# A change to a kernel

A Trainium2 kernel in raw Bass. Each change is traced through the code before it is run; then its result is given, and at the end why.

## The inputs

From the reference program:

~~~python
D_MODEL = 1024
BATCH = 1
SEQ = 1024
DEPTH = 1
DEC_BATCH = 8
DEC_SEQ = 4
PAST_LEN = 1024
PAGE_SIZE = 128
HEAD_DIM = 64
N_HEADS_A = D_MODEL // HEAD_DIM
D_ATTN = N_HEADS_A * HEAD_DIM
DILATED_BRANCHES = ((128, 1), (512, 4), (2048, 16))
MAX_WINDOW = max(w for w, _ in DILATED_BRANCHES)
BLK = 128
ATTN_SCALE = HEAD_DIM ** -0.5
N_BUCKETS = 32
MAX_EXACT = N_BUCKETS // 2
MAX_DISTANCE = MAX_WINDOW
SSM_HEAD_DIM = 64
N_HEADS_S = D_MODEL // SSM_HEAD_DIM
D_SSM = N_HEADS_S * SSM_HEAD_DIM
SSM_GROUPS = 2
D_STATE = 128
CONV_WIDTH = 4
CONV_DIM = D_SSM + 2 * SSM_GROUPS * D_STATE
SSD_CHUNK = 128
D_MIX = D_ATTN + D_SSM
D_IN_PROJ = 3 * D_ATTN + D_SSM + CONV_DIM + N_HEADS_S
D_FF = 4 * D_MODEL
EPS = 1e-6
kernel_name = 'hymba_dilated_ssd_decoder_step'
_drawn_inputs = setup_inputs
def setup_inputs(seed: int = 0) -> dict:
    key = jax.random.key(seed)
    ks = jax.random.split(key, 24)
    nrm = jax.random.normal
    win_buf = min(MAX_WINDOW, PAST_LEN)
    def gain(k, n):
        return 1.0 + 0.05 * nrm(k, (DEPTH, n), jnp.float32)
    dt0 = jnp.exp(jax.random.uniform(ks[12], (DEPTH, N_HEADS_S), jnp.float32, math.log(1e-3), math.log(1e-1)))
    return {
        'x_prompt': nrm(ks[0], (BATCH, SEQ, D_MODEL), jnp.float32),
        'x_sample': nrm(ks[1], (DEC_BATCH, DEC_SEQ, D_MODEL), jnp.float32),
        'cache_attn_k': nrm(ks[2], (DEPTH, DEC_BATCH, win_buf, N_HEADS_A, HEAD_DIM), jnp.float32),
        'cache_attn_v': nrm(ks[3], (DEPTH, DEC_BATCH, win_buf, N_HEADS_A, HEAD_DIM), jnp.float32),
        'state_conv': nrm(ks[4], (DEPTH, DEC_BATCH, CONV_WIDTH - 1, CONV_DIM), jnp.float32),
        'state_ssm': 0.1 * nrm(ks[5], (DEPTH, DEC_BATCH, N_HEADS_S, SSM_HEAD_DIM, D_STATE), jnp.float32),
        'norm_mix': gain(ks[6], D_MODEL),
        'w_in': nrm(ks[7], (DEPTH, D_MODEL, D_IN_PROJ), jnp.float32) * D_MODEL ** -0.5,
        'q_norm': gain(ks[8], HEAD_DIM),
        'k_norm': gain(ks[9], HEAD_DIM),
        'rel_bias': 0.5 * nrm(ks[10], (N_BUCKETS, N_HEADS_A), jnp.float32),
        'conv_w': nrm(ks[11], (DEPTH, CONV_WIDTH, CONV_DIM), jnp.float32) * CONV_WIDTH ** -0.5,
        'conv_b': 0.01 * nrm(ks[13], (DEPTH, CONV_DIM), jnp.float32),
        'dt_bias': dt0 + jnp.log(-jnp.expm1(-dt0)),
        'a_log': jnp.log(jax.random.uniform(ks[14], (DEPTH, N_HEADS_S), jnp.float32, 1.0, 16.0)),
        'd_skip': 1.0 + 0.1 * nrm(ks[15], (DEPTH, N_HEADS_S), jnp.float32),
        'ssm_norm': gain(ks[16], D_SSM),
        'w_out': nrm(ks[17], (DEPTH, D_MIX, D_MODEL), jnp.float32) * D_MIX ** -0.5,
        'norm_ffn': gain(ks[18], D_MODEL),
        'w_up': nrm(ks[19], (DEPTH, D_MODEL, D_FF), jnp.float32) * D_MODEL ** -0.5,
        'w_down': nrm(ks[20], (DEPTH, D_FF, D_MODEL), jnp.float32) * D_FF ** -0.5,
    }
def setup_inputs(seed=0):
    import zlib
    import numpy as np
    out = dict(_drawn_inputs(seed))
    spreads = {}
    factors = {'q_norm': 8.0, 'conv_b': 2.808}
    for name, (base, spread) in spreads.items():
        noise = np.random.default_rng([zlib.crc32(name.encode()), seed]).standard_normal(out[name].shape)
        drawn = base * np.exp(spread * noise) if base else spread * noise
        out[name] = jnp.asarray(drawn.astype(out[name].dtype))
    for name, factor in factors.items():
        out[name] = (out[name] * factor).astype(out[name].dtype)
    return out
~~~

## The kernel

This version passes the check below. Parts that the changes do not touch are left out, as marked.

~~~python
import math
from contextlib import ExitStack
from dataclasses import dataclass
import numpy as np
import concourse.bass as bass
from concourse import mybir
from concourse.alu_op_type import AluOpType as ALU
ACT = mybir.ActivationFunctionType
F32 = mybir.dt.float32
F32R = mybir.dt.float32r
AX = mybir.AxisListType.X
P = 128
# ... lines 13 to 15 left out
NT = SEQ // P
NB_DEC, T_DEC = 8, 4
NS = NB_DEC * T_DEC
# ... lines 19 to 22 left out
NH = D // HD
# ... lines 24 to 93 left out
        self.primed, self.sems, self.stack = primed, [], ExitStack()
# ... lines 95 to 97 left out
        self.dram = dram
# ... lines 99 to 106 left out
    def sems(self, name, n=1):
        stack = self.part.stack if self.part else self.stack
        made = [stack.enter_context(self.nc.semaphore(f"{name}{i}")) for i in range(n)]
        if self.part:
            self.part.sems += made
            if self.part.primed:
                self.unprimed += made
        return made if n > 1 else made[0]
# ... lines 115 to 139 left out
    dram = kit.dram
# ... lines 141 to 148 left out
class Ring:
    def __init__(self, kit, mem):
# ... lines 151 to 154 left out
        self.loaded = kit.sems("w_loaded", 2)
        self.hi_made, self.split = kit.sems("w_hi"), kit.sems("w_split")
        self.made = kit.sems("proj_made")
    def load(self, eng, dram, n):
        if n >= 2:
            eng.wait_ge(self.split, max(2 * (n - 1), 3))
        eng.dma_start(self.raw[:, n % 2, :], dram["w_feat"][n]).then_inc(self.loaded[n % 2], 16)
    def split_part(self, kit, pool, n, half, parts):
        j, ks = n % 2, slice(half * KD // parts, (half + 1) * KD // parts)
        raw = self.raw[:, j, :].rearrange("p (k m) -> p k m", k=KD)[:, ks, :]
        if half == 0:
            pool.wait_ge(self.loaded[j], 16 * (n // 2 + 1))
# ... lines 167 to 173 left out
    def cast_half(self, kit, pool, n, half):
        j, ks = n % 2, slice(half * KD // 2, (half + 1) * KD // 2)
        raw = self.raw[:, j, :].rearrange("p (k m) -> p k m", k=KD)[:, ks, :]
        if half == 0:
            pool.wait_ge(self.loaded[j], 16 * (n // 2 + 1))
# ... lines 179 to 181 left out
    def low_quarter(self, pool, n, quarter):
        j, ks = n % 2, slice(quarter * KD // 4, (quarter + 1) * KD // 4)
# ... lines 184 to 188 left out
    def split_first(self, kit, pool, n, half):
        ks = slice(half * KD // 2, (half + 1) * KD // 2)
        raw = self.raw[:, n, :].rearrange("p (k m) -> p k m", k=KD)[:, ks, :]
        if half == 0:
            pool.wait_ge(self.loaded[n], 16)
# ... lines 194 to 204 left out
def project(kit, block, opened, small, ring, x_hi, x_lo, x_rinv, neg_a):
    nc, dram = kit.nc, kit.dram
# ... lines 207 to 210 left out
    with ExitStack() as mem:
# ... lines 212 to 258 left out
        def _(sp):
# ... lines 260 to 264 left out
            sp.dma_start(bias[:], dram["dt_bias"].partition_broadcast(P)).then_inc(dt_loaded, 16)
            sp.dma_start(neg_a[:], dram["a_log"].partition_broadcast(P)).then_inc(dt_loaded, 16)
# ... lines 267 to 310 left out
        def _(pool):
            def split_v(o, part):
                ks = slice(part * KD // V_PARTS, (part + 1) * KD // V_PARTS)
# ... lines 314 to 669 left out
def weave(kit, block, opened, v_copied, store_rest, opening, ring, x_hi, x_lo, x_rinv, neg_a):
    nc, dram = kit.nc, kit.dram
# ... lines 672 to 740 left out
    with ExitStack() as mem:
# ... lines 742 to 1084 left out
        def _(act):
# ... lines 1086 to 1101 left out
            def columns(part):
                return slice(part * 512, (part + 1) * 512)
# ... lines 1104 to 1116 left out
            def cast_v(h):
                act.wait_ge(v_loaded, 16 * (h // 2 + 1))
                if h >= 2:
                    act.wait_ge(multiplied, TICKS * (h - 1))
                act.activation(v_two[:, h % 2, :, 0:HD], v_raw[:, :, h % 2 * HD:(h % 2 + 1) * HD],
                               ACT.Copy).then_inc(v_cast, 1)
# ... lines 1123 to 1154 left out
            for part in range(2):
                cast_k(0, part)
                cast_q(part, slice(0, HD))
                cast_q(part, slice(HD, P))
# ... lines 1159 to 1162 left out
            act.dma_start(dram["cum_rows"], cum_t).then_inc(opening.rows_stored, 16)
# ... lines 1164 to 1166 left out
            def tick(n):
                if n == FIRST + 1:
                    cast_v(0)
# ... lines 1170 to 1176 left out
                if n >= 0 and h < NH:
                    if n % TICKS == 1:
                        cast_k(h, 0)
                        cast_q(0, slice(0, HD))
                    if n % TICKS == 2:
                        cast_q(0, slice(HD, P))
                        cast_q_low(0)
                    if n % TICKS == 3:
                        cast_k(h, 1)
                        cast_q(1, slice(0, HD))
                    if n % TICKS == 4:
                        cast_q(1, slice(HD, P))
                        cast_q_low(1)
                    if n % TICKS == 8:
                        cast_v(h)
# ... lines 1192 to 1241 left out
HQ = NH // QUARTERS
WQ = HQ * HD
class Ahead:
    def __init__(self, kit, mem, sems):
# ... lines 1246 to 1251 left out
        self.w_loaded, self.a_loaded, self.loaded = sems
# ... lines 1253 to 1257 left out
    def load(self, sp, dram):
        for k in range(3):
            self.load_a(sp, dram, k)
        for k in range(2):
            self.load_w(sp, dram, k)
        sp.dma_start(self.xbc[:], dram["xbc"][:, SEQ:NTOK].rearrange("(f p) t -> p f t", p=P)).then_inc(self.loaded, 16)
        sp.dma_start(self.zT[:], dram["z"][:, SEQ:NTOK].rearrange("(f p) t -> p f t", p=P)).then_inc(self.loaded, 16)
        sp.dma_start(self.dt[:], dram["dt"][SEQ:NTOK, :]).then_inc(self.loaded, 16)
        for j in range(QUARTERS):
            sp.dma_start(self.dt_quarters[j * NS:(j + 1) * NS, :],
                         dram["dt"][SEQ:NTOK, j * HQ:(j + 1) * HQ]).then_inc(self.loaded, 16)
KP = 2
NKT = VT + 1
NKEYS = FAR + DENSE + NS
class Mixed:
    pass
def mixers(kit, block, opening, woven, ahead, skip, y_all, y_sums):
    nc, dram = kit.nc, kit.dram
    R = NH * T_DEC
    NC = NT
    KB = NPAIR // KP
    VS = 3
    with ExitStack() as mem:
        def sb(n, s, d=F32):
            return mem.enter_context(nc.sbuf_tensor(n, s, d))
        def ps(n, w):
            return mem.enter_context(nc.psum_tensor(n, [P, w], F32))
        dt, cum, decays = opening.dt, opening.cum, opening.decays
        zT, b_tok = sb("ssd_z", [P, KD, P]), sb("ssd_btok", [P, 2 * P])
        q_all, bias, bias_new = sb("sa_q", [P, NPAIR, NS]), sb("sa_bias", [R, NKEYS]), sb("sa_biasnew", [R, T_DEC])
        low, den, rden = sb("sa_min", [R, 1]), sb("sa_den", [R, 1]), sb("sa_rden", [P, 1])
        xdt, grown_1, xbc_odd = sb("ssd_xdt", [P, D]), sb("ssd_grown1", [P, NH // 2, P]), sb("ssd_xbc1", [P, XBC_TILES, P])
        p_new, p_turned = sb("sa_pnew", [P, R], F32R), sb("sa_pT", [P, VT, 2 * R], F32R)
        probs, _ = sb("sa_p", [R, NKEYS + 2 * NS]), sb("sa_gap", [P, 152])
        kT, q_diag = sb("sa_k", [P, KB, KP, NKEYS]), sb("sa_qdiag", [P, NPAIR, R])
        grown_0, _, xw = sb("ssd_grown0", [P, NH // 2, P]), sb("ssd_gap", [P, 2, P]), sb("ssd_xw", [P, D])
        mixm_even, xbc_even, mixm_odd = sb("ssd_m0", [P, NH, P]), sb("ssd_xbc0", [P, XBC_TILES, P]), sb("ssd_m1", [P, NH, P])
        mixm, xbc, grown = (mixm_even, mixm_odd), (xbc_even, xbc_odd), (grown_0, grown_1)
        with nc.sbuf_tensor("sa_v", [P, VT, D], F32) as v:
            pass
        v_lo, v_hi = sb("sa_vlo", [P, VT, D], F32R), sb("sa_vhi", [P, VS, D], F32R)
        state, new_stack = sb("ssd_state", [P, D]), sb("sa_vnew", [P, D], F32R)
        sq, own = sb("ssd_sq", [P, KD, P]), sb("sa_own", [P, D])
        o_tok = ahead.o_tok
        x_ps, in_ps, off_ps = (ps(f"ssd_{n}", 512) for n in ("xturn", "in", "off"))
        s_ps = ps("sa_s", 1024)
        misc_ps, in_odd_ps, t_ps = ps("ssd_misc", 512), ps("ssd_in1", 512), ps("sa_t", 512)
# ... lines 1305 to 1311 stand in the diff
         state_made, state_decayed, state_summed, gated, squared, sq_summed, normed, norm_kept, stored) = (
             kit.sems(f"ssd_{n}") for n in (
                 "zeroed", "xturned", "bcb", "xkept", "xdtdone", "xwdone", "btokkept",
                 "cbmasked", "seglow", "segexp", "mixdone", "indone", "grownexp", "growndone",
                 "yskipped", "stdone", "stdecayed", "stsummed", "gated", "squared",
                 "sqsummed", "normsum", "normkept", "stored"))
        k_loaded, v_loaded = kit.sems("sa_kloaded", KB), kit.sems("sa_vloaded", VT)
        common, new_loaded, q_loaded, placed, new_biased = (kit.sems(f"sa_{n}") for n in (
            "common", "newloaded", "qloaded", "placed", "newbias"))
        (k_used, biased, exped, inverted, spread, p_flipped, p_kept, p_split, v_cast, v_split, v_used, owned,
         gathered, o_kept) = (
            kit.sems(f"sa_{n}") for n in (
                "kused", "biased", "exped", "inverted", "spread", "pflipped", "pkept", "psplit", "vcast",
                "vsplit", "vused", "owned", "gathered", "okept"))
        mixed.state_made = state_made
        mixed.k_used, mixed.in_made, mixed.mix_made = k_used, in_made, mix_made
        mixed.state_summed, mixed.y_skipped, mixed.gated = state_summed, y_skipped, gated
        mixed.normed, mixed.norm_kept, mixed.v_used, mixed.owned, mixed.o_kept = normed, norm_kept, v_used, owned, o_kept
        mixed.stored, mixed.v_split, mixed.gathered = stored, v_split, gathered
        mixed.t_ps = t_ps
        mixed.scores, mixed.chunks, mixed.values = KB * NB_DEC, NC, VT * NB_DEC
        def heads(ap):
            return ap.rearrange("p (h c) -> p h c", c=HD)
        def per_head(ap, w=HD):
            return ap.unsqueeze(2).broadcast_to([P, ap.shape[1], w])
        def half(g):
            return slice(g * 512, (g + 1) * 512)
        def norm_ps(n):
            return off_ps if n + 1 < NC else misc_ps
        @block.sync
        def _(sp):
            def load_chunk(n):
                j, cols = n % 2, slice(n * P, (n + 1) * P)
                if n >= 2:
                    sp.wait_ge(x_turned, 2 * (n - 1))
                    sp.wait_ge(bcb_made, n - 1)
                    sp.wait_ge(y_skipped, 2 * (n - 1))
                if n >= 3:
                    sp.wait_ge(grown_made, 2 * (n - 2))
                sp.dma_start(xbc[j][:], dram["xbc"][:, cols].rearrange("(f p) t -> p f t", p=P)).then_inc(loaded[j], 16)
            def load_z(n):
                if n:
# ... lines 1354 to 1365 stand in the diff
                        sp.wait_ge(k_used, KB * (b - 1) + u + 1)
                    sp.dma_start(kT[:, u, :, 0:FAR + DENSE],
                                 dram["cache_k"][b][:, u * KP * (FAR + DENSE):(u + 1) * KP * (FAR + DENSE)]
                                 .rearrange("p (f t) -> p f t", f=KP)).then_inc(k_loaded[u], 16)
            def load_v(b):
                for t in range(VT):
                    if b >= 1:
                        sp.wait_ge(v_used, VT * (b - 1) + t + 1)
                    sp.dma_start(v[:, t, :], dram["cache_v"][b][:, t * D:(t + 1) * D]).then_inc(v_loaded[t], 16)
            qk = dram["qk"].rearrange("(f p) t -> p f t", p=P)
            sp.wait_ge(woven.ring.split, 2 * woven.dense)
            sp.dma_start(q_all[:], qk[:, 0:NPAIR, SEQ:NTOK]).then_inc(q_loaded, 16)
            sp.wait_ge(woven.scored, NT * NH)
            for u in range(KB):
                sp.dma_start(kT[:, u, :, FAR + DENSE:],
                             qk[:, NPAIR + u * KP:NPAIR + (u + 1) * KP, SEQ:NTOK]).then_inc(q_loaded, 16)
            load_k(0)
            sp.wait_ge(kit.skewed, 16 * 2 * T_DEC)
            sp.dma_start(bias[:, 0:NKEY], dram["bias_sample"]).then_inc(common, 16)
            sp.wait_ge(opening.rows_stored, 16)
# ... lines 1386 to 1399 stand in the diff
            load_z(0)
            sp.wait_ge(woven.tail_stored, 16)
# ... lines 1402 to 1414 stand in the diff
                    ahead.load(sp, dram)
            sp.wait_ge(state_summed, 2 * NC)
            sp.dma_start(dram["ssm_p"], state[:]).then_inc(stored, 16)
            sp.wait_ge(stored, 16)
        @block.tensor
        def _(pe):
            def sample_scores(b, u):
                if u == 0:
                    pe.wait_ge(placed, 2 * (b + 1))
                    if b:
                        pe.wait_ge(owned, b)
                    else:
                        pe.wait_ge(q_loaded, 16 * (KB + 1))
                pe.wait_ge(k_loaded[u], 16 * (b + 1))
                for c, w in ((0, 512), (512, NKEYS - 512)):
                    for i in range(KP):
                        f = u * KP + i
                        mm = pe.matmul(s_ps[i * R:(i + 1) * R, c:c + w], q_diag[:, f, :], kT[:, u, i, c:c + w],
                                       start=(f < KP), stop=(f >= NPAIR - KP))
                mm.then_inc(k_used, 1)
            def sample_turn(b):
                pe.wait_ge(exped, 2 * b + 2)
                if b:
                    pe.wait_ge(o_kept, b)
                kit.settle(pe)
                for t in range(VT):
                    pe.transpose(t_ps[:, t * R:(t + 1) * R], probs[:, t * P:(t + 1) * P], kit.c(C_IDENT, R, R))
                pe.transpose(t_ps[0:3 * NS, VT * R:NKT * R], probs[:, VT * P:NKEYS + 2 * NS],
                             kit.c(C_IDENT, R, R)).then_inc(p_flipped, 1)
            def sample_values(b, t):
                u = VT * b + t
                if t == 0:
                    pe.wait_ge(p_kept, 2 * b + 2)
                    pe.wait_ge(p_split, 2 * b + 2)
                pe.wait_ge(v_cast, u + 1 if u < VS else u + 2)
                pe.wait_ge(v_split, u + 1 if u < VS else u + 2)
                def stacked(c):
                    return pe.matmul(s_ps[:, c:c + 512], p_turned[:, t, :], v_hi[:, u % VS, c:c + 512],
                                     start=(t == 0), stop=(t == VT - 1))
                def high_by_low(c):
                    return pe.matmul(s_ps[0:R, c:c + 512], p_turned[:, t, 0:R], v_lo[:, t, c:c + 512],
                                     start=False, stop=False)
                first, second = (high_by_low, stacked) if t == VT - 1 else (stacked, high_by_low)
                for c in (0, 512):
                    first(c)
# ... lines 1460 to 1476 left out
            def turn_x(n, g):
                if g == 0:
                    pe.wait_ge(loaded[n % 2], 16 * (n // 2 + 1))
                if 2 * n + g:
                    pe.wait_ge(x_kept, 2 * n + g)
                for f in range(4):
                    mm = pe.transpose(x_ps[:, f * P:(f + 1) * P], xbc[n % 2][:, 4 * g + f, :], kit.c(C_IDENT, P))
                mm.then_inc(x_turned, 1)
            def norm_sums(n):
                pe.wait_ge(sq_summed, 2 * (n + 1))
                if n + 1 < NC:
                    pe.wait_ge(state_summed, 2 * (n + 2))
                else:
                    pe.wait_ge(mix_made, 4 * NC)
# ... lines 1491 to 1504 left out
            def inner(n, g):
# ... lines 1506 to 1511 left out
                for f in range(4):
                    if f % 2 == 0:
                        pe.wait_ge(mix_made, 4 * n + 2 * g + f // 2 + 1)
                    def out(r):
                        return y_ps[g][r * HD:(r + 1) * HD, f * P:(f + 1) * P]
                    def cols(r):
                        return slice((8 * g + 2 * f + r) * HD, (8 * g + 2 * f + r + 1) * HD)
                    for r in range(2):
                        mm = pe.matmul(out(r), xdt[:, cols(r)], mixm[n % 2][:, 8 * g + 2 * f + r, :], start=True, stop=(n == 0))
                    if n:
                        for r in range(2):
                            mm = pe.matmul(out(r), state[:, cols(r)], grown[g][:, 2 * f + r, :], start=False, stop=True)
                mm.then_inc(in_made, 1)
            def chunk_start(n):
                j = n % 2
                pe.wait_ge(loaded[j], 16 * (n // 2 + 1))
                if n >= 1:
                    pe.wait_ge(btok_kept, n)
                    pe.wait_ge(mix_made, 4 * n)
                for g in range(2):
                    pe.transpose(misc_ps[:, g * P:(g + 1) * P], xbc[j][:, KD + g, :], kit.c(C_IDENT, P))
                for g in range(2):
                    mm = pe.matmul(misc_ps[:, (2 + g) * P:(3 + g) * P], xbc[j][:, KD + g, :],
                                   xbc[j][:, KD + 2 + g, :], start=True, stop=True)
                mm.then_inc(bcb_made, 1)
            pe.wait_ge(woven.biased, NT * NH)
            for u in range(KB):
                sample_scores(0, u)
            pe.wait_ge(woven.lo_kept, TICKS * NH)
            pe.wait_ge(woven.evicted, 3 * woven.tiles)
            pe.wait_ge(woven.o_split, 2 * NH)
            turn_x(0, 0)
            turn_x(0, 1)
            chunk_start(0)
            sample_turn(0)
            for n in range(NC):
                if n:
                    inner(n, 0)
                    sample_scores(n, 0)
                    sample_scores(n, 1)
                    sample_gather(n - 1)
                    sample_scores(n, 2)
                    sample_scores(n, 3)
                    states(n, 0)
                    inner(n, 1)
                    if n + 1 < NC:
# ... lines 1558 to 1563 stand in the diff
                    states(n, 1)
                    inner(n, 1)
                sample_values(n, 0)
                if n == 0:
# ... lines 1568 to 1584 stand in the diff
        @block.gpsimd
        def _(pool):
            def place(b):
                if b:
                    pool.wait_ge(k_used, KB * b)
                for h in range(2):
                    if b or h:
                        pool.wait_ge(placed, 2 * b + h)
                    rows = q_diag[h * HD:(h + 1) * HD]
                    cols = bass.AP(rows.tensor, rows.offset + h * T_DEC,
                                   [list(rows.ap[0]), [R + 2 * T_DEC, NPAIR], [1, T_DEC]])
                    pool.tensor_copy(cols, q_all[h * HD:(h + 1) * HD, :, b * T_DEC:(b + 1) * T_DEC]).then_inc(placed, 1)
                pool.wait_ge(placed, 2 * b + 2)
            def new_bias(b):
                c = FAR + DENSE + b * T_DEC
                if b:
                    pool.wait_ge(biased, 2 * b)
                    pool.memset(bias[:, c - T_DEC:c], -NEG)
                pool.tensor_copy(bias[:, c:c + T_DEC], bias_new[:]).then_inc(new_biased, 1)
                pool.wait_ge(new_biased, b + 1)
            def weigh_x(n):
                pool.wait_ge(x_kept, 2 * n + 2)
                if n:
                    pool.wait_ge(state_made, 2 * n)
                pool.tensor_tensor(heads(xw[:]), heads(xdt[:]), per_head(decays[:, 1, n, :]), ALU.mult).then_inc(xw_made, 1)
            def sum_squares(n):
                by_group = sq[:].rearrange("p (g f) t -> p g f t", g=2)
                pool.wait_ge(squared, n + 1)
                pool.tensor_tensor(by_group[:, :, 0:2], by_group[:, :, 0:2], by_group[:, :, 2:4], ALU.add).then_inc(sq_summed, 1)
                pool.wait_ge(sq_summed, 2 * n + 1)
                pool.tensor_tensor(by_group[:, :, 0], by_group[:, :, 0], by_group[:, :, 1], ALU.add).then_inc(sq_summed, 1)
            def grow(n, g):
                pool.wait_ge(grown_exp, 2 * n + g - 1)
                pool.wait_ge(loaded[n % 2], 16 * (n // 2 + 1))
                pool.tensor_tensor(grown[g][:], grown[g][:],
                                   xbc[n % 2][:, KD + 2 + g, :].unsqueeze(1).broadcast_to([P, NH // 2, P]),
                                   ALU.mult).then_inc(grown_made, 1)
            def decay(n, g):
                pool.wait_ge(in_made, 2 * n + g + 1)
                pool.wait_ge(state_summed, 2 * n + g - 1)
                pool.tensor_tensor(heads(state[:, half(g)]), heads(state[:, half(g)]),
                                   per_head(decays[:, 2, n, 8 * g:8 * g + 8]), ALU.mult).then_inc(state_decayed, 1)
            pool.wait_ge(woven.scored, NT * NH)
            pool.memset(q_diag[:], 0.0).then_inc(zeroed, 1)
            pool.wait_ge(q_loaded, 16 * (KB + 1))
            pool.wait_ge(zeroed, 1)
            place(0)
            pool.wait_ge(common, 16)
            pool.tensor_copy(bias_new[:], bias[:, FAR + DENSE:NKEY]).then_inc(zeroed, 1)
            pool.wait_ge(zeroed, 2)
            pool.memset(bias[:, FAR + DENSE + T_DEC:NKEYS], -NEG).then_inc(zeroed, 1)
            pool.wait_ge(zeroed, 3)
            new_bias(0)
            pool.wait_ge(woven.multiplied, TICKS * NH)
            pool.wait_ge(woven.ring.made, woven.dense)
            pool.memset(p_new[3 * NS:P, :].bitcast(F32), 0.0).then_inc(zeroed, 1)
            pool.wait_ge(zeroed, 4)
            weigh_x(0)
            pool.wait_ge(woven.tail_stored, 16)
            pool.wait_ge(woven.feat_stored, woven.stores)
            pool.wait_ge(xw_made, 1)
            pool.memset(new_stack[3 * NS:P, :].bitcast(F32), 0.0).then_inc(zeroed, 1)
            pool.wait_ge(zeroed, 5)
            for n in range(NC):
                if n:
                    decay(n, 0)
                    new_bias(n)
                if n + 1 < NC:
                    place(n + 1)
                if n:
                    decay(n, 1)
                    sum_squares(n - 1)
                if n + 1 < NC:
                    grow(n + 1, 0)
# ... lines 1659 to 1673 stand in the diff
                act.wait_ge(seg_low, 4 * (4 * n + q + 1))
# ... lines 1675 to 1681 stand in the diff
            def segment_next(n, q):
                act.wait_ge(grown_exp, 2 * n + q // 2 - 1)
                segment(n, q)
            def keep_b(n):
                act.wait_ge(bcb_made, n + 1)
                if n:
                    act.wait_ge(state_made, 2 * n)
                act.activation(b_tok[:], misc_ps[:, 0:2 * P], ACT.Copy).then_inc(btok_kept, 1)
            def keep_probs(b):
                act.wait_ge(p_flipped, b + 1)
                if b:
                    act.wait_ge(v_used, VT * b)
                act.activation(p_turned[:, :, 0:R], t_ps[:, 0:VT * R].rearrange("p (t r) -> p t r", t=VT),
                               ACT.Copy).then_inc(p_kept, 1)
                act.activation(p_new[0:3 * NS, :], t_ps[0:3 * NS, VT * R:NKT * R], ACT.Copy).then_inc(p_kept, 1)
            def spread_den(b):
                act.wait_ge(inverted, b + 1)
                act.activation(rden[R:P, :], rden[0:R, :], ACT.Copy).then_inc(spread, 1)
            def cast_v(b, t):
                u = VT * b + t
                act.wait_ge(v_loaded[t], 16 * (b + 1))
                if u >= VS:
                    act.wait_ge(v_used, u - VS + 1)
                act.activation(v_hi[:, u % VS, :], v[:, t, :], ACT.Copy).then_inc(v_cast, 1)
            def exponent(b):
                act.wait_ge(biased, 2 * b + 2)
                act.activation(probs[:, NKEYS:].rearrange("p (s k) -> p s k", s=2),
                               probs[:, NKEYS - NS:NKEYS].unsqueeze(1).broadcast_to([R, 2, NS]), ACT.Exp, bias=low[:],
                               scale=-1.0).then_inc(exped, 1)
                act.wait_ge(exped, 2 * b + 1)
                act.activation(probs[:, 0:NKEYS], probs[:, 0:NKEYS], ACT.Exp, bias=low[:], scale=-1.0,
                               accum_out=den[:]).then_inc(exped, 1)
            def square(n):
                act.wait_ge(gated, n + 1)
                if n:
                    act.wait_ge(normed, n)
                act.wait_ge(y_skipped, 2 * n + 2)
                act.activation(sq[:], y_all[:, :, n * P:(n + 1) * P], ACT.Square).then_inc(squared, 1)
            segment(0, 0)
            segment(0, 1)
            woven.act_tail()
            segment(0, 2)
            segment(0, 3)
            exponent(0)
            keep_b(0)
            act.wait_ge(woven.o_kept, 2 * NH)
            for j in range(2):
# ... lines 1729 to 1744 stand in the diff
                    keep_probs(n)
                spread_den(n)
                if n + 1 < NC:
                    keep_b(n + 1)
                    cast_v(n, 3)
                    cast_v(n, 4)
                    grow_exp(n + 1, 1)
                    segment_next(n + 1, 2)
                    segment_next(n + 1, 3)
            mixed.act_tail = square, cast_v
        @block.vector
        def _(dve):
            def mix(n, q):
                m = mixm[n % 2][:, 4 * q:4 * q + 4, :]
                dve.wait_ge(seg_exp, 4 * n + q + 1)
                dve.wait_ge(cb_masked, n + 1)
                dve.tensor_tensor(m, m, cb[:, q // 2, :].unsqueeze(1).broadcast_to([P, 4, P]),
                                  ALU.mult).then_inc(mix_made, 1)
            def mask_cb(n):
                dve.wait_ge(btok_kept, n + 1)
                dve.tensor_tensor(cb, cb, kit.c(C_UPPER, P).unsqueeze(1).broadcast_to([P, 2, P]),
                                  ALU.mult).then_inc(cb_masked, 1)
            def add_skip(n, g):
                dve.wait_ge(in_made, 2 * n + g + 1)
                for f in range(4 * g, 4 * g + 4):
                    op = dve.scalar_tensor_tensor(out=y_all[:, f, n * P:(n + 1) * P], in0=xbc[n % 2][:, f, :],
                                                  scalar=skip[:, f:f + 1], in1=y_ps[g][:, f % 4 * P:(f % 4 + 1) * P],
                                                  op0=ALU.mult, op1=ALU.add)
                op.then_inc(y_skipped, 1)
            def gate(n):
                dve.wait_ge(y_skipped, 2 * n + 2)
                yt = y_all[:, :, n * P:(n + 1) * P]
                dve.wait_ge(z_loaded, 16 * (n + 1))
                dve.tensor_tensor(yt, yt, zT[:], ALU.mult).then_inc(gated, 1)
            def weigh(n, g):
                dve.wait_ge(x_turned, 2 * n + g + 1)
                if n and g == 0:
                    dve.wait_ge(xw_made, n)
                    dve.wait_ge(in_made, 2 * n)
                dve.tensor_tensor(heads(xdt[:, half(g)]), heads(x_ps[:]), per_head(dt[:, n, 8 * g:8 * g + 8]),
                                  ALU.mult).then_inc(x_kept, 1)
            def add_state(n, g):
                dve.wait_ge(state_made, 2 * n + g + 1)
                if n == 0:
                    if g == 0:
# ... lines 1790 to 1820 left out
            def split_v(b, t):
                u = VT * b + t
                dve.wait_ge(v_cast, u + 1 if u < VS else u + 2)
                dve.tensor_tensor(v_lo[:, t, :], v[:, t, :], v_hi[:, u % VS, :].bitcast(F32),
                                  ALU.subtract).then_inc(v_split, 1)
            def split_new():
                dve.wait_ge(v_cast, VS + 1)
# ... lines 1828 to 1831 left out
                if b:
                    dve.wait_ge(gathered, b)
                dve.wait_ge(spread, b + 1)
                dve.scalar_tensor_tensor(out=own[:], in0=s_ps[:], scalar=rden[:], in1=kit.c(C_DIAG, D), op0=ALU.mult,
                                         op1=ALU.mult).then_inc(owned, 1)
            def keep_out(b):
                dve.wait_ge(gathered, b + 1)
                if b:
                    dve.wait_ge(o_kept, b)
                    dve.tensor_tensor(o_tok[:], o_tok[:], t_ps[:, 0:WQ], ALU.add).then_inc(o_kept, 1)
                else:
                    dve.tensor_copy(o_tok[:], t_ps[:, 0:WQ]).then_inc(o_kept, 1)
            softmax_min(0)
            weigh(0, 0)
            weigh(0, 1)
            mask_cb(0)
            mix(0, 0)
            mix(0, 1)
            split_probs(0)
            mix(0, 2)
            mix(0, 3)
            for n in range(NC):
                if n:
                    mix(n, 2)
                    mix(n, 3)
                    add_skip(n, 0)
                    split_v(n, 0)
                    split_v(n, 1)
                    gate(n - 1)
                    softmax_min(n)
                    keep_out(n - 1)
                    add_state(n, 0)
                    add_skip(n, 1)
                    invert(n)
                    split_v(n, 2)
                    split_probs(n)
                    add_state(n, 1)
                else:
                    add_state(0, 0)
                    invert(0)
                    split_v(0, 0)
                    add_state(0, 1)
                    split_v(0, 1)
                    add_skip(0, 0)
                    split_v(0, 2)
                    add_skip(0, 1)
# ... lines 1878 to 1887 stand in the diff
                        keep_norm(n - 1)
                    keep_own(n)
            mixed.dve_tail = keep_own, gate, keep_out, keep_norm, split_v
    return mixed
def outward(kit, block, mixed, ahead, spent, neg_a, skip, gain, gain_ffn, h, y_sums):
    nc, dram = kit.nc, kit.dram
    sums, sq = y_sums[:, 0, :], y_sums[:, 1, :]
    QS = KD * KD
    PIECES = [7 + KD * (i // 3) + (0, 3, 6)[i % 3] for i in range(2 * NB_DEC)]
    OFF_AT = {q: i // 2 for i, q in enumerate(PIECES) if i % 2 == 0}
    STATE_AT = {q: i // 2 for i, q in enumerate(PIECES) if i % 2 == 1}
    INVERT_AT = {8 + 2 * i: i for i in range(8)}
    SCALE_AT = {25 + 4 * k: k for k in range(KD)}
    TURN_AT = 54
    with ExitStack() as mem:
        def sb(n, s, d=F32):
            return mem.enter_context(nc.sbuf_tensor(n, s, d))
        w_raw, stage, xbc, zT, dt = ahead.w_raw, ahead.stage, ahead.xbc, ahead.zT, ahead.dt
        with ExitStack() as early:
            def sb(n, s, d=F32):
                return early.enter_context(nc.sbuf_tensor(n, s, d))
            state = sb("ss_state", [P, 3, D])
            x_tok, xdt, xw = sb("ss_x", [P, WQ]), sb("ss_xdt", [P, WQ]), sb("ss_xw", [P, WQ])
        def sb(n, s, d=F32):
            return mem.enter_context(nc.sbuf_tensor(n, s, d))
        sb("ff_gap", [P, 25344 // 4])
        root_s = sb("ys_root", [P, 2, NS])
        sb("ff_gap2", [P, 8])
        decays, dta, dta_own = sb("ss_decays", [P, 2, HQ]), sb("ss_dta", [NS, NH]), sb("ss_dtaown", [NS, NB_DEC, NH])
        total, c_own = sb("ss_total", [P, NB_DEC, NH]), sb("ss_cown", [P, 2, 2, NS])
        steps, y, skipped = sb("ss_steps", [NS, NH, NS]), sb("ss_y", [P, WQ]), sb("ss_skip", [P, KD, NS])
        w_hi, w_lo = sb("wo_hi", [P, 2, KD, P], F32R), sb("wo_lo", [P, 2, KD, P], F32R)
        kit.m_at = nc.sbuf_base
        m_split = sb("mix_split", [P, KD, 2, NTOK], F32R)
        m_hi, m_lo = m_split[:, :, 0, :], m_split[:, :, 1, :]
        yT = h[:, :, SEQ:NTOK]
        with ExitStack() as early:
            def sb(n, s, d=F32):
                return early.enter_context(nc.sbuf_tensor(n, s, d))
            sq_s, b_tok, cb = sb("ys_sq", [P, KD, NS]), sb("ss_btok", [P, P]), sb("ss_cb", [P, NS])
            b_own, mixm = sb("ss_bown", [P, 2, P]), sb("ss_m", [P, HQ, NS])
        with nc.psum_tensor("ff_ps", [P, 8 * 512], F32) as ff_ps:
            pass
        acc_a = mem.enter_context(nc.psum_tensor("wo_psa", [P, 3 * 512], F32))
        with ExitStack() as early:
            in_ps, off_ps = (early.enter_context(nc.psum_tensor(f"ss_{n}", [P, D], F32)) for n in ("in", "off"))
# ... lines 1934 to 1939 left out
        w_loaded, a_loaded, loaded = ahead.w_loaded, ahead.a_loaded, ahead.loaded
# ... lines 1941 to 1949 left out
        (dta_made, x_turned, bc_made, sums_made, kept, cb_masked, steps_made, seg_made, seg_exp, mix_made, xdt_made,
         xw_made, in_made, in_kept, zeroed, owned, off_made, off_summed, state_made, total_made, total_exp, decayed,
# ... lines 1952 to 1994 left out
        def quarter(j):
            return slice(j * NS, (j + 1) * NS)
# ... lines 1997 to 2000 left out
        def part(half):
            return slice(half * HN, (half + 1) * HN)
# ... lines 2003 to 2091 left out
        def _(sp):
# ... lines 2093 to 2108 left out
            for k in range(3, KD):
                sp.wait_ge(a_lo_made, k - 2)
                ahead.load_a(sp, dram, k)
                if k == KD - 1:
                    sp.wait_ge(mixed.gated, mixed.chunks)
                    sp.wait_ge(mixed.in_made, 2 * mixed.chunks)
# ... lines 2115 to 2215 left out
        def _(pe):
# ... lines 2217 to 2268 left out
            pe.wait_ge(loaded, 112)
# ... lines 2270 to 2294 left out
            for q in range(QS):
# ... lines 2296 to 2299 left out
                if q == KD:
# ... lines 2301 to 2303 left out
                    for f in range(HQ):
                        for j in range(QUARTERS):
                            mm = pe.matmul(in_ps[quarter(j), f * HD:(f + 1) * HD], mixm[quarter(j), f, :],
                                           xdt[quarter(j), f * HD:(f + 1) * HD], start=True, stop=True)
                    mm.then_inc(in_made, 1)
# ... lines 2309 to 2454 left out
        def _(act):
# ... lines 2456 to 2458 left out
            square, cast_v = mixed.act_tail
            act.wait_ge(mixed.k_used, mixed.scores)
            act.wait_ge(mixed.in_made, 2 * mixed.chunks - 1)
# ... lines 2462 to 2466 left out
            cast_v(mixed.chunks - 1, 3)
            cast_v(mixed.chunks - 1, 4)
            act.wait_ge(mixed.in_made, 2 * mixed.chunks)
# ... lines 2470 to 2484 left out
            act.activation(mixm[:].rearrange("p h t -> p (h t)"), off_ps[:, 0:HQ * NS], ACT.Exp).then_inc(seg_exp, 1)
# ... lines 2486 to 2660 left out
        def _(dve):
# ... lines 2662 to 2725 left out
            dve.wait_ge(loaded, 112)
# ... lines 2727 to 2739 left out
            dve.tensor_tensor(mixm[:], mixm[:], cb[:].unsqueeze(1).broadcast_to([P, HQ, NS]), ALU.mult).then_inc(mix_made, 1)
# ... lines 2741 to 2744 left out
            for q in range(KD - 1, QS):
                if q % KD == KD - 1 and q < QS - 1:
                    evict(q // KD)
                if q == KD:
                    dve.wait_ge(in_made, 1)
# ... lines 2750 to 2763 left out
                if q == max(STATE_AT):
                    dve.wait_ge(off_made, NB_DEC)
                    dve.wait_ge(in_made, 1)
# ... lines 2767 to 3111 left out
        kit = Kit(nc, stack, dram)
# ... lines 3113 to 3115 left out
        kit.scan_at = nc.sbuf_base
# ... lines 3117 to 3133 left out
        kit.low_at = nc.sbuf_base
# ... lines 3135 to 3184 left out
_SCRATCH = {"xbc": (XBC, NTOK), "z": (D, NTOK), "dt": (NPAD, NH), "mix": (D, SEQ), "table": (NH, LLEN), "bias_rows": (NH * P, SEQ),
            "bias_sample": (NH * T_DEC, NKEY), "qk_low": (2 * D, SEQ), "cum_rows": (NT * NH, P), "part": (D, NTOK),
# ... lines 3187 to 3191 left out
    arrays, dram = {}, {}
    for name, a in lay_out(inputs).items():
        arrays[f"in_{name}"] = a
        dram[name] = nc.dram_tensor(f"in_{name}", a.shape, F32, kind="ExternalInput").ap()
    for name, shape in _OUTS.items():
        dram[name] = nc.dram_tensor(f"out_{name}", shape, F32, kind="ExternalOutput").ap()
    for name, shape in _SCRATCH.items():
        dram[name] = nc.dram_tensor(f"tmp_{name}", shape, F32).ap()
# ... lines 3200 to 3217 left out
~~~

## The check

Each version is built for the chip and then run in the instruction-level simulator with its race detector on. The run must end, and the outputs must be finite and agree with the reference within bounds. A version can fail by a data race, a semaphore race, a deadlock, NaN or inf, wrong values, a read of memory that it has not written, or a refusal by the build. The simulator fills memory that was never written with NaN and refuses most reads of bytes that still belong to an earlier tile. The race detector takes semaphore waits and drains, with what follows from them, as order. Queue order serves between TensorE's matmuls and transposes, except in the row-tile case below; on another engine it does not order a compute instruction's write after an earlier compute instruction's read, whatever the distance. It also counts as data races, when nothing orders them, two engines on one PSUM bank and 32-partition quadrant, reads included; two matmuls from different row tiles of one tiling mode into one bank and quadrant; and two Pool instructions in which different Q7 cores both read or both write the same 16 partitions, the cores being counted from each operand's start partition. A wait on an engine's compute instruction covers its earlier compute instructions. Most reads of SBUF or PSUM bytes last written under another tensor's name are refused, padding included.

## Change 1, to the kernel above

~~~diff
--- before.py
+++ after.py
@@ -1305,7 +1305,7 @@
         y_ps = in_ps, in_odd_ps
         cb = misc_ps[:, 2 * P:4 * P].rearrange("p (g t) -> p g t", g=2)
         mixed = Mixed()
-        loaded, rows_loaded = kit.sems("ssd_loaded", 2), kit.sems("ssd_rows", 2)
+        loaded, rows_loaded = kit.sems("ssd_loaded", 2), kit.sems("ssd_rows", 4)
         z_loaded = kit.sems("ssd_zloaded")
         (zeroed, x_turned, bcb_made, x_kept, xdt_made, xw_made, btok_kept, cb_masked,
          seg_low, seg_exp, mix_made, in_made, grown_exp, grown_made, y_skipped,
@@ -1354,12 +1354,13 @@
                     sp.wait_ge(gated, n)
                 sp.dma_start(zT[:], dram["z"][:, n * P:(n + 1) * P].rearrange("(f p) t -> p f t", p=P)
                              ).then_inc(z_loaded, 16)
-            def load_rows(n):
+            def load_rows(n, g):
+                hs = slice(8 * g, 8 * g + 8)
                 if n >= 2:
-                    sp.wait_ge(in_made, 2 * (n - 1))
-                sp.dma_start(mixm[n % 2][:].rearrange("p h t -> p (h t)"),
-                             dram["cum_rows"][n * NH:(n + 1) * NH, :].rearrange("h t -> (h t)").partition_broadcast(P)
-                             ).then_inc(rows_loaded[n % 2], 16)
+                    sp.wait_ge(in_made, 2 * (n - 2) + g + 1)
+                sp.dma_start(mixm[n % 2][:, hs, :].rearrange("p h t -> p (h t)"),
+                             dram["cum_rows"][n * NH + 8 * g:n * NH + 8 * g + 8, :].rearrange("h t -> (h t)").partition_broadcast(P)
+                             ).then_inc(rows_loaded[2 * (n % 2) + g], 16)
             def load_k(b):
                 for u in range(KB):
                     if b >= 1:
@@ -1386,14 +1387,16 @@
             sp.wait_ge(woven.biased, NT * NH)
             sp.wait_ge(woven.flipped, TICKS * NH)
             sp.wait_ge(woven.feat_stored, woven.xbc_stores)
-            load_rows(0)
+            load_rows(0, 0)
+            load_rows(0, 1)
             load_chunk(0)
             sp.wait_ge(woven.multiplied, TICKS * NH)
             load_v(0)
             woven.store_last(sp)
             for i in range(3):
                 sp.dma_start(own[i * NS:(i + 1) * NS, :], dram["v"][SEQ:NTOK, :]).then_inc(new_loaded, 16)
-            load_rows(1)
+            load_rows(1, 0)
+            load_rows(1, 1)
             sp.wait_ge(woven.ring.made, woven.dense)
             load_chunk(1)
             sp.wait_ge(woven.feat_stored, woven.stores)
@@ -1402,13 +1405,15 @@
             for j in range(2):
                 sp.wait_ge(woven.mix_stored[j], 16 * NPAIR)
             for n in range(NC):
+                if n + 2 < NC:
+                    load_rows(n + 2, 0)
                 if n + 1 < NC:
                     load_k(n + 1)
                 if n:
                     load_z(n)
                 if n + 2 < NC:
                     load_chunk(n + 2)
-                    load_rows(n + 2)
+                    load_rows(n + 2, 1)
                 if n + 1 < NC:
                     load_v(n + 1)
                 if n == NC - 2:
@@ -1558,6 +1563,8 @@
                         chunk_start(n + 1)
                     sample_turn(n)
                     states(n, 1)
+                    if n + 1 < NC:
+                        turn_x(n + 1, 0)
                 else:
                     states(n, 0)
                     inner(n, 0)
@@ -1568,17 +1575,17 @@
                     chunk_start(n + 1)
                 sample_values(n, 1)
                 if n + 1 < NC:
-                    turn_x(n + 1, 0)
+                    turn_x(n + 1, 1 if n else 0)
                 sample_values(n, 2)
                 if n == 0:
                     pe.wait_ge(zeroed, 5)
                     pe.wait_ge(v_cast, VS + 1)
                     pe.wait_ge(v_split, VS + 1)
                 sample_new_values(n)
-                if n + 1 < NC:
-                    turn_x(n + 1, 1)
                 if n:
                     norm_sums(n - 1)
+                else:
+                    turn_x(1, 1)
                 sample_values(n, 3)
                 sample_values(n, 4)
             mixed.pe_tail = sample_gather, turn_out, norm_sums
@@ -1659,15 +1666,16 @@
                     weigh_x(n + 1)
                     grow(n + 1, 1)
                 if n == 1:
-                    pool.wait_ge(rows_loaded[0], 32)
+                    for g in range(2):
+                        pool.wait_ge(rows_loaded[g], 32)
                     kit.clear(pool)
             mixed.sum_squares = sum_squares
         @block.scalar
         def _(act):
             def segment(n, q):
                 m = mixm[n % 2]
-                if q == 0:
-                    act.wait_ge(rows_loaded[n % 2], 16 * (n // 2 + 1))
+                if q % 2 == 0:
+                    act.wait_ge(rows_loaded[2 * (n % 2) + q // 2], 16 * (n // 2 + 1))
                 for h in range(4 * q, 4 * q + 4):
                     act.activation(m[:, h, :], m[:, h, :], ACT.Relu, bias=cum[:, n, h:h + 1],
                                    scale=-1.0).then_inc(seg_low, 1)
@@ -1675,7 +1683,7 @@
                 act.activation(m[:, 4 * q:4 * q + 4, :], m[:, 4 * q:4 * q + 4, :], ACT.Exp,
                                scale=-1.0).then_inc(seg_exp, 1)
             def grow_exp(n, g):
-                act.wait_ge(rows_loaded[n % 2], 16 * (n // 2 + 1))
+                act.wait_ge(rows_loaded[2 * (n % 2) + g], 16 * (n // 2 + 1))
                 if n >= 2:
                     act.wait_ge(in_made, 2 * n + g - 1)
                 act.activation(grown[g][:], mixm[n % 2][:, 8 * g:8 * g + 8, :], ACT.Exp).then_inc(grown_exp, 1)
@@ -1729,16 +1737,24 @@
                 act.wait_ge(woven.mix_stored[j], 16 * NPAIR)
             keep_probs(0)
             for n in range(NC):
-                for t in range(VS):
-                    cast_v(n, t)
-                if n == 0:
+                cast_v(n, 0)
+                if n:
+                    if n + 1 < NC:
+                        grow_exp(n + 1, 0)
+                        segment_next(n + 1, 0)
+                    cast_v(n, 1)
+                    cast_v(n, 2)
+                    if n + 1 < NC:
+                        segment_next(n + 1, 1)
+                else:
+                    cast_v(0, 1)
+                    cast_v(0, 2)
                     act.wait_ge(new_loaded, 48)
                     act.wait_ge(woven.feat_stored, woven.stores)
                     act.activation(new_stack[0:3 * NS, :], own[0:3 * NS, :], ACT.Copy).then_inc(v_cast, 1)
-                if n + 1 < NC:
-                    grow_exp(n + 1, 0)
-                    segment_next(n + 1, 0)
-                    segment_next(n + 1, 1)
+                    grow_exp(1, 0)
+                    segment_next(1, 0)
+                    segment_next(1, 1)
                 if n:
                     exponent(n)
                     square(n - 1)
@@ -1878,10 +1894,13 @@
                     split_new()
                 if n + 1 < NC:
                     mask_cb(n + 1)
+                    if n:
+                        weigh(n + 1, 0)
                     split_v(n, 3)
-                    weigh(n + 1, 0)
+                    weigh(n + 1, 1 if n else 0)
                     split_v(n, 4)
-                    weigh(n + 1, 1)
+                    if n == 0:
+                        weigh(1, 1)
                     mix(n + 1, 0)
                     mix(n + 1, 1)
                     if n:
~~~

### Trace

1. The diff, hunk by hunk.
   - `rows_loaded` goes from two semaphores to four.
   - `load_rows(n, g)` moves 8 heads of `cum_rows` into half g of `mixm[n % 2]`. Its wait becomes `in_made >= 2*(n-2)+g+1`, its semaphore index `2*(n%2)+g`.
   - The first calls, for chunks 0 and 1, are doubled.
   - SP loop: `load_rows(n+2, 0)` leads the trip; `load_rows(n+2, 1)` keeps the old place.
   - PE: for n >= 1, `turn_x(n+1, 0)` follows `states(n, 1)` and `turn_x(n+1, 1)` follows `sample_values(n, 1)`. Trip 0 keeps its order. Bank: `x_ps`.
   - Pool: two waits of 32 stand before `kit.clear`.
   - ACT: `segment` and `grow_exp` wait per half. For n >= 1, `grow_exp(n+1, 0)` and `segment_next(n+1, 0)` go ahead of `cast_v(n, 1)`.
   - DVE: for n >= 1, `weigh(n+1, 0)` goes before `split_v(n, 3)` and `weigh(n+1, 1)` before `split_v(n, 4)`.

2. Shapes of the new DMA. NH = 16, so `hs` is 0:8 or 8:16, and each partition receives 8*128 = 1024 contiguous fp32. The source rows are n*16+8g to n*16+8g+7; for n = 7, g = 1 that is 120 to 127 of 128. The partition count is 128 on both sides. The operand is legal and the two halves cover all 16 heads.

3. Can the early half load overwrite bytes still in use? `load_rows(2, 0)` waits for `in_made` 1, which is `inner(0, 0)`; `load_rows(2, 1)` waits for 2; `load_rows(7, 1)` waits for 12, `inner(5, 1)`. `inner(n, g)` reads `mixm[n % 2][:, 8 * g + 2 * f + r, :]`, only heads 8g to 8g+7. It waits for `mix_made` up to 4n+2g+2, so both DVE `mix` calls of that half have finished, and behind each the ACT segment through `seg_exp`. The other reader is `grow_exp(n, g)`. Its count is 2n+g-1, and `segment_next` waits for `2 * n + q // 2 - 1`, the same number, before overwriting. All accesses to the half therefore precede the DMA, while `inner(n, 1)` reads disjoint bytes.

4. Does each ACT reader wait for its own half? `segment(n, q)` touches heads 4q to 4q+3. q = 0 and 1 lie in half 0, q = 2 and 3 in half 1; the wait is taken at q = 0 and q = 2 on index `2*(n%2)+q//2`. `grow_exp(n, g)` reads `8 * g:8 * g + 8` and waits on index `2*(n%2)+g`. Chunks n and n+2 share a semaphore with values 16 and 32. The later DMA is issued only after `in_made` has shown the earlier chunk was waited for and consumed, so two loads in flight never fill one count, the hazard the Trainium skill describes on its DMA page.

5. Is the clear still safe? Pool's wait used to prove that SP had reached `load_rows(2)` after `load_chunk(2)`. A wait on index 0 alone would prove only the top of SP trip 0. The added wait on index 1 proves the old point, past every printed `woven` wait. ACT's late `woven.feat_stored` wait in trip 0 is before `grow_exp(2, 1)`, whose `grown_exp` value 4 Pool waits for in `grow(2, 1)`. Could chunk 4's increment meet the wait for 32? Its issue needs `inner(2, g)`, which follows ACT's own wait for chunk 2's 32, so 32 is always reached by chunk 2. The body of `kit.clear` is left out, but its list is not altered by a printed line.

6. Can SP now block itself? In trip 0, `load_rows(2, 0)` waits for `inner(0, 0)`; chunk 0's rows and data, chunk 1, v(0) and z(0) were issued earlier. For n >= 1, `inner(n, 0)` is the first PE work of the trip and the `load_k(n+1)` behind it already needs `sample_scores(n, 0)`, later on PE. The K tiles for trip n were issued in SP trip n-1. No cycle arises.

7. ACT reorder, n = 1. `cast_v(1, 0)` waits for `v_used` 3. `grow_exp(2, 0)` waits for rows(2, 0), issued in SP trip 0, and `in_made` 3, `inner(1, 0)`. Does `inner(1, 0)` need any later ACT work? Its printed inputs are `mix(1, 0)`, `mix(1, 1)`, `grown` half 0, `state` and `xdt`, all fed from ACT trip 0; a few of its wait lines are left out. DVE reaches `split_v(1, 1)` only after `add_skip(1, 0)`, which also needs `inner(1, 0)`. The delayed `cast_v(1, 1)` adds no circular wait. At n = 7 both guards fail and only the casts remain.

8. Does the reorder change counts? `v_cast` remains 1, 2, 3, then 4 for `new_stack`, then u+2; the cast sequence is unaltered. `seg_low`, `seg_exp` and `grown_exp` are also raised in the same sequence, so `seg_low >= 4 * (4 * n + q + 1)` still names the right segment.

9. PE and DVE order, n = 1. `turn_x(2, 0)` waits for `x_kept` 4, which is `weigh(1, 1)` in DVE trip 0, and for chunk 2. It then overwrites `x_ps`, whose last reader that wait covers. `turn_x(2, 1)` waits for `x_kept` 5, `weigh(2, 0)`. Can DVE reach that while PE stands after `sample_values(1, 1)`? Before it come `split_v(1, 2)`, `split_probs(1)`, `add_state(1, 1)` and `mask_cb(2)`. `cast_v(1, 2)` needs `v_used` 5, trip 0; `keep_probs(1)` needs `sample_turn(1)`, already issued; `add_state(1, 1)` needs `states(1, 1)`; `mask_cb(2)` needs `keep_b(2)`, hence `chunk_start(2)`, `state_made` 4 and `invert(1)`. All stand ahead of `turn_x(2, 0)` on PE or earlier on DVE. Only `split_v(1, 3)`, whose cast needs `v_used` 6 from `sample_values(1, 0)`, follows. `weigh(2, 1)` then needs `turn_x(2, 1)`, which PE issues before `sample_values(1, 3)` wants `split_v(1, 3)`. No cycle.

10. Is `xdt` free when `weigh(n+1, 0)` comes earlier? It waits for `xw_made` n+1, Pool's `weigh_x(n)`, and `in_made` 2n+2, `inner(n, 1)`. Those are all the printed readers, in both halves. Chunk buffers: `load_chunk(n+2)` waits for `x_turned` 2(n+1), the turns of chunk n; turn order is still (n, 0), (n, 1). For `load_chunk(2)` that is 2, met before the loop.

11. Could another user of `x_ps` collide with the earlier transposes? `states` and `norm_sums` are partly left out; the printed `norm_ps` and the `state_summed` wait indicate `off_ps`, while `weigh` is the only printed reader of `x_ps`. No printed line shows a conflict. Two extra semaphores are small against the 256 on the core, of which some are reserved, although the live total cannot be formed.

12. Every changed wait matches its half, count and reader. The riskiest new access is the early DMA into half 0 of `mixm`, closed by `sp.wait_ge(in_made, 2 * (n - 2) + g + 1)`; the riskiest order is `turn_x(n+1, 1)` against `weigh(n+1, 0)`, closed by `turn_x`'s wait for `x_kept`. The forecast is a pass, with remaining doubt in the omitted lines.

Verdict before the run: it passes the check (chance of passing: 87 in 100).

### Result

The version passed the check. It also gave the right result on a Trainium2 chip.

## Why change 1 passed

A near version failed with a semaphore race:

~~~text
SemaphoreRace: Activation (I-12766) waits for semaphore $209 ssd_rows0 >= 16, which can be met by SP (I-11157) (incremented it to 16) and also by SP (I-11158) (incremented it to 32): on hardware the wait may pass after either.
~~~

From that version to this one:

~~~diff
--- before.py
+++ after.py
@@ -1306,5 +1306,5 @@
         cb = misc_ps[:, 2 * P:4 * P].rearrange("p (g t) -> p g t", g=2)
         mixed = Mixed()
-        loaded, rows_loaded = kit.sems("ssd_loaded", 2), kit.sems("ssd_rows", 2)
+        loaded, rows_loaded = kit.sems("ssd_loaded", 2), kit.sems("ssd_rows", 4)
         z_loaded = kit.sems("ssd_zloaded")
         (zeroed, x_turned, bcb_made, x_kept, xdt_made, xw_made, btok_kept, cb_masked,
@@ -1361,5 +1361,5 @@
                 sp.dma_start(mixm[n % 2][:, hs, :].rearrange("p h t -> p (h t)"),
                              dram["cum_rows"][n * NH + 8 * g:n * NH + 8 * g + 8, :].rearrange("h t -> (h t)").partition_broadcast(P)
-                             ).then_inc(rows_loaded[n % 2], 16)
+                             ).then_inc(rows_loaded[2 * (n % 2) + g], 16)
             def load_k(b):
                 for u in range(KB):
@@ -1667,5 +1667,6 @@
                     grow(n + 1, 1)
                 if n == 1:
-                    pool.wait_ge(rows_loaded[0], 64)
+                    for g in range(2):
+                        pool.wait_ge(rows_loaded[g], 32)
                     kit.clear(pool)
             mixed.sum_squares = sum_squares
@@ -1675,5 +1676,5 @@
                 m = mixm[n % 2]
                 if q % 2 == 0:
-                    act.wait_ge(rows_loaded[n % 2], 32 * (n // 2) + 8 * q + 16)
+                    act.wait_ge(rows_loaded[2 * (n % 2) + q // 2], 16 * (n // 2 + 1))
                 for h in range(4 * q, 4 * q + 4):
                     act.activation(m[:, h, :], m[:, h, :], ACT.Relu, bias=cum[:, n, h:h + 1],
@@ -1683,5 +1684,5 @@
                                scale=-1.0).then_inc(seg_exp, 1)
             def grow_exp(n, g):
-                act.wait_ge(rows_loaded[n % 2], 32 * (n // 2) + 16 * (g + 1))
+                act.wait_ge(rows_loaded[2 * (n % 2) + g], 16 * (n // 2 + 1))
                 if n >= 2:
                     act.wait_ge(in_made, 2 * n + g - 1)
~~~

The easiest place to break was the completion count of the split row loads. `load_rows(0, 0)` and `load_rows(0, 1)` are issued back to back with no wait between them, because the wait stands under `if n >= 2`.

In the near version both increment `rows_loaded[n % 2]`. ACT's wait for half 0, `32 * (n // 2) + 8 * q + 16`, is 16 at n = 0, q = 0. The message says that wait on `ssd_rows0` can be met by either of two SP instructions, one taking it to 16 and the next to 32; likely these are the two half loads of chunk 0. The DMA page of the Trainium skill gives the ground: engines finish independently, completion is not FIFO per issuing engine, and two DMAs in flight on one semaphore can fill each other's count. ACT could then read half 0 before it landed.

The passing version increments `rows_loaded[2 * (n % 2) + g]`, so each half has its own count. The next load on that semaphore, chunk n+2, waits for `in_made` 2n+g+1; that product needs `mix_made` for the half, hence `seg_exp`, hence ACT's earlier wait. So 16 and 32 each have one meaning. The four-semaphore allocation and the changed ACT and Pool waits follow from this.

The trace in hindsight. Step 4 decided it: separate semaphores per half, and the next load on each gated by `in_made`, so "two loads in flight never fill one count". That is the hazard the near version met. Recounted: `load_rows(7, 1)` waits for 2*5+1+1 = 12; `load_rows(2, 0)` waits for 1; `weigh(1, 1)` brings `x_kept` to 4; `weigh(2, 0)` to 5.

Steps 7, 9 and 11 rest partly on left-out lines of `inner`, `states` and `norm_sums`, and step 5 on the unseen body of `kit.clear`. The passing run settles those doubts for the simulator, and the correct result on the chip stands on its own.

To carry over. When one DMA is split into two that are in flight together, check that each piece has its own semaphore wherever a consumer waits for one piece alone, and that the next load on that semaphore is ordered after the wait for the earlier count, or after the increments which that wait counts.
